# Expert phases of the MoE: the split of low-part weight work between Pool and Vector, and the PSUM-bank waits of the scatter steps

A Trainium2 kernel in raw Bass, reviewed for correctness before it was run.

## The reference

~~~python
import jax, jax.numpy as jnp
from jax import lax
import numpy as np
D_MODEL = 2048
BATCH = 1
SEQ = 256
DEPTH = 2
CHUNK = 64
Q_BLOCK = 128
MLA_HEADS = 8
MLA_Q_RANK = 512
MLA_KV_RANK = 512
MLA_NOPE = 128
MLA_ROPE = 64
MLA_V = 128
ROPE_THETA = 10000.0
GLA_HEADS = 4
GLA_DK = 128
GLA_DV = 256
GLA_GATE_RANK = 16
GLA_GATE_NORM = 16.0
SGU_BLOCK = 128
SGU_DFF = 2 * D_MODEL
SGU_HALF = SGU_DFF // 2
SGU_GROUPS = 16
SGU_GROUP_DIM = SGU_HALF // SGU_GROUPS
N_EXPERTS = 16
N_GROUPS = 4
EXPERTS_PER_GROUP = N_EXPERTS // N_GROUPS
GROUP_SCORE_K = 2
TOP_K = 2
D_EXPERT = 512
ALPHA = (2.0 * DEPTH) ** 0.25
BETA = (8.0 * DEPTH) ** -0.25
EPS = 1e-6
N_EVEN = (DEPTH + 1) // 2
N_ODD = DEPTH // 2
EVEN_WIDTHS = (MLA_Q_RANK, MLA_KV_RANK, MLA_ROPE,
               GLA_HEADS * GLA_DK, GLA_HEADS * GLA_DK, GLA_HEADS * GLA_DV,
               GLA_GATE_RANK, GLA_HEADS * GLA_DV)
EVEN_SPLITS = tuple(int(c) for c in np.cumsum(EVEN_WIDTHS)[:-1])
EVEN_IN = int(sum(EVEN_WIDTHS))
MIX_WIDTH = MLA_HEADS * MLA_V + GLA_HEADS * GLA_DV
kernel_name = "hybrid_mla_gla_gmlp_groupmoe_deepnorm"
def layer_norm(x, g, b):
    xf = x.astype(jnp.float32)
    mu = jnp.mean(xf, -1, keepdims=True)
    var = jnp.mean(jnp.square(xf - mu), -1, keepdims=True)
    return ((xf - mu) * lax.rsqrt(var + EPS) * g + b).astype(x.dtype)
def rms_norm(x, g):
    xf = x.astype(jnp.float32)
    return (xf * lax.rsqrt(jnp.mean(jnp.square(xf), -1, keepdims=True) + EPS) * g).astype(x.dtype)
def rope_tables(positions):
    inv = 1.0 / (ROPE_THETA ** (jnp.arange(0, MLA_ROPE, 2, dtype=jnp.float32) / MLA_ROPE))
    ang = positions.astype(jnp.float32)[..., None] * inv
    return jnp.cos(ang), jnp.sin(ang)
def apply_rope(x, cos, sin):
    x1, x2 = jnp.split(x.astype(jnp.float32), 2, axis=-1)
    return jnp.concatenate([x1 * cos - x2 * sin, x2 * cos + x1 * sin], -1).astype(x.dtype)
def mla(c_q, c_kv, k_rope, g_q, g_kv, w_uq, w_ukv, cos, sin):
    B, S, _ = c_q.shape
    q = jnp.einsum('bsr,rhd->bshd', rms_norm(c_q, g_q), w_uq)
    q_nope = q[..., :MLA_NOPE]
    q_rot = apply_rope(q[..., MLA_NOPE:], cos[:, :, None], sin[:, :, None])
    kv = jnp.einsum('bsr,rhd->bshd', rms_norm(c_kv, g_kv), w_ukv)
    k_nope, v = kv[..., :MLA_NOPE], kv[..., MLA_NOPE:]
    k_rot = apply_rope(k_rope, cos, sin)
    scale = (MLA_NOPE + MLA_ROPE) ** -0.5
    n_blk = S // Q_BLOCK
    qn = q_nope.reshape(B, n_blk, Q_BLOCK, MLA_HEADS, MLA_NOPE).transpose(1, 0, 2, 3, 4)
    qr = q_rot.reshape(B, n_blk, Q_BLOCK, MLA_HEADS, MLA_ROPE).transpose(1, 0, 2, 3, 4)
    key_chunk = jnp.arange(S) // CHUNK
    def block(args):
        i, qn_b, qr_b = args
        s = (jnp.einsum('bqhd,bkhd->bhqk', qn_b, k_nope)
             + jnp.einsum('bqhd,bkd->bhqk', qr_b, k_rot)).astype(jnp.float32) * scale
        q_chunk = (i * Q_BLOCK + jnp.arange(Q_BLOCK)) // CHUNK
        mask = key_chunk[None, :] <= q_chunk[:, None]
        p = jax.nn.softmax(jnp.where(mask, s, -jnp.inf), axis=-1).astype(v.dtype)
        return jnp.einsum('bhqk,bkhd->bqhd', p, v)
    o = lax.map(block, (jnp.arange(n_blk), qn, qr))
    return o.transpose(1, 0, 2, 3, 4).reshape(B, S, MLA_HEADS * MLA_V)
def gla(q, k, v, gate_lr, g_out, w_gk2, b_gk2, g_norm):
    B, S, _ = q.shape
    nc = S // CHUNK
    log_g = jax.nn.log_sigmoid((gate_lr @ w_gk2 + b_gk2).astype(jnp.float32)) / GLA_GATE_NORM
    qh = q.astype(jnp.float32).reshape(B, nc, CHUNK, GLA_HEADS, GLA_DK) * GLA_DK ** -0.5
    kh = k.astype(jnp.float32).reshape(B, nc, CHUNK, GLA_HEADS, GLA_DK)
    vh = v.astype(jnp.float32).reshape(B, nc, CHUNK, GLA_HEADS, GLA_DV)
    cum = jnp.cumsum(log_g.reshape(B, nc, CHUNK, GLA_HEADS, GLA_DK), axis=2)
    cum_end = cum[:, :, -1]
    k_dec = kh * jnp.exp(cum_end[:, :, None] - cum)
    upd = jnp.einsum('bclhk,bclhv->bchkv', k_dec, vh)
    decay = jnp.exp(cum_end)
    def step(state, inp):
        d, u = inp
        state = d[..., None] * state + u
        return state, state
    init = jnp.zeros((B, GLA_HEADS, GLA_DK, GLA_DV), jnp.float32)
    _, states = lax.scan(step, init, (decay.transpose(1, 0, 2, 3), upd.transpose(1, 0, 2, 3, 4)))
    o = jnp.einsum('bclhk,cbhkv->bclhv', qh, states)
    o = o.reshape(B, S, GLA_HEADS, GLA_DV).astype(q.dtype)
    o = rms_norm(o, g_norm) * jax.nn.silu(g_out.reshape(B, S, GLA_HEADS, GLA_DV))
    return o.reshape(B, S, GLA_HEADS * GLA_DV)
def spatial_gating(h, ln_g, ln_b, w_s, b_s):
    B, S, _ = h.shape
    u, v = h[..., :SGU_HALF], h[..., SGU_HALF:]
    v = layer_norm(v, ln_g, ln_b)
    nb = S // SGU_BLOCK
    vb = v.reshape(B, nb, SGU_BLOCK, SGU_GROUPS, SGU_GROUP_DIM)
    pos_chunk = jnp.arange(SGU_BLOCK) // CHUNK
    mask = pos_chunk[None, :] <= pos_chunk[:, None]
    w = jnp.where(mask[None], w_s, jnp.zeros_like(w_s))
    mixed = jnp.einsum('gij,bnjgc->bnigc', w, vb) + b_s.T[None, None, :, :, None]
    return u * mixed.reshape(B, S, SGU_HALF)
def grouped_moe(x, router_w, router_b, w_gate, w_up, w_down):
    B, S, D = x.shape
    t = x.reshape(B * S, D)
    scores = jax.nn.sigmoid((t @ router_w).astype(jnp.float32))
    biased = scores + router_b.astype(jnp.float32)
    grp = biased.reshape(-1, N_GROUPS, EXPERTS_PER_GROUP)
    grp_score = lax.top_k(grp, GROUP_SCORE_K)[0].sum(-1)
    best = jnp.argmax(grp_score, axis=-1)
    in_grp = jnp.repeat(jax.nn.one_hot(best, N_GROUPS, dtype=jnp.bool_), EXPERTS_PER_GROUP, axis=-1)
    _, idx = lax.top_k(jnp.where(in_grp, biased, -jnp.inf), TOP_K)
    gate = jnp.take_along_axis(scores, idx, axis=1)
    gate = gate / jnp.sum(gate, -1, keepdims=True)
    combine = jnp.einsum('tk,tke->te', gate, jax.nn.one_hot(idx, N_EXPERTS, dtype=jnp.float32)).astype(t.dtype)
    y = jnp.zeros_like(t)
    for e in range(N_EXPERTS):
        h = jax.nn.silu(t @ w_gate[e]) * (t @ w_up[e])
        y = y + combine[:, e:e + 1] * (h @ w_down[e])
    return y.reshape(B, S, D)
def setup_inputs(seed: int = 0) -> dict:
    key = jax.random.key(seed)
    ks = iter(jax.random.split(key, 32))
    nrm = lambda shape, s: jax.random.normal(next(ks), shape, jnp.float32) * s
    gain = lambda shape: 1.0 + nrm(shape, 0.02)
    offset = jax.random.randint(next(ks), (BATCH, 1), 0, 1024, jnp.int32) * CHUNK
    return {
        "x": nrm((BATCH, SEQ, D_MODEL), 1.0),
        "positions": offset + jnp.arange(SEQ, dtype=jnp.int32)[None, :],
        "ev_w_in": nrm((N_EVEN, D_MODEL, EVEN_IN), D_MODEL ** -0.5),
        "ev_q_norm": gain((N_EVEN, MLA_Q_RANK)),
        "ev_kv_norm": gain((N_EVEN, MLA_KV_RANK)),
        "ev_w_uq": nrm((N_EVEN, MLA_Q_RANK, MLA_HEADS, MLA_NOPE + MLA_ROPE), MLA_Q_RANK ** -0.5),
        "ev_w_ukv": nrm((N_EVEN, MLA_KV_RANK, MLA_HEADS, MLA_NOPE + MLA_V), MLA_KV_RANK ** -0.5),
        "ev_w_gk2": nrm((N_EVEN, GLA_GATE_RANK, GLA_HEADS * GLA_DK), GLA_GATE_RANK ** -0.5),
        "ev_b_gk2": nrm((N_EVEN, GLA_HEADS * GLA_DK), 0.1),
        "ev_gla_norm": gain((N_EVEN, GLA_DV)),
        "ev_w_out": nrm((N_EVEN, MIX_WIDTH, D_MODEL), MIX_WIDTH ** -0.5 * BETA),
        "od_w_in": nrm((N_ODD, D_MODEL, SGU_DFF), D_MODEL ** -0.5),
        "od_sgu_ln_g": gain((N_ODD, SGU_HALF)),
        "od_sgu_ln_b": nrm((N_ODD, SGU_HALF), 0.02),
        "od_w_s": nrm((N_ODD, SGU_GROUPS, SGU_BLOCK, SGU_BLOCK), SGU_BLOCK ** -0.5),
        "od_b_s": gain((N_ODD, SGU_GROUPS, SGU_BLOCK)),
        "od_w_out": nrm((N_ODD, SGU_HALF, D_MODEL), SGU_HALF ** -0.5 * BETA),
        "ln_mix_g": gain((DEPTH, D_MODEL)),
        "ln_mix_b": nrm((DEPTH, D_MODEL), 0.02),
        "ln_ffn_g": gain((DEPTH, D_MODEL)),
        "ln_ffn_b": nrm((DEPTH, D_MODEL), 0.02),
        "router_w": nrm((D_MODEL, N_EXPERTS), D_MODEL ** -0.5),
        "router_b": nrm((N_EXPERTS,), 0.01),
        "moe_w_gate": nrm((DEPTH, N_EXPERTS, D_MODEL, D_EXPERT), D_MODEL ** -0.5),
        "moe_w_up": nrm((DEPTH, N_EXPERTS, D_MODEL, D_EXPERT), D_MODEL ** -0.5),
        "moe_w_down": nrm((DEPTH, N_EXPERTS, D_EXPERT, D_MODEL), D_EXPERT ** -0.5 * BETA),
    }
def reference(x, positions, ev_w_in, ev_q_norm, ev_kv_norm, ev_w_uq, ev_w_ukv, ev_w_gk2,
              ev_b_gk2, ev_gla_norm, ev_w_out, od_w_in, od_sgu_ln_g, od_sgu_ln_b, od_w_s,
              od_b_s, od_w_out, ln_mix_g, ln_mix_b, ln_ffn_g, ln_ffn_b, router_w, router_b,
              moe_w_gate, moe_w_up, moe_w_down):
    cos, sin = rope_tables(positions)
    for i in range(DEPTH):
        j = i // 2
        if i % 2 == 0:
            h = x @ ev_w_in[j]
            c_q, c_kv, k_r, g_q, g_k, g_v, g_lr, g_o = jnp.split(h, EVEN_SPLITS, axis=-1)
            o_a = mla(c_q, c_kv, k_r, ev_q_norm[j], ev_kv_norm[j], ev_w_uq[j], ev_w_ukv[j], cos, sin)
            o_b = gla(g_q, g_k, g_v, g_lr, g_o, ev_w_gk2[j], ev_b_gk2[j], ev_gla_norm[j])
            mix = jnp.concatenate([o_a, o_b], axis=-1) @ ev_w_out[j]
        else:
            h = jax.nn.gelu(x @ od_w_in[j])
            mix = spatial_gating(h, od_sgu_ln_g[j], od_sgu_ln_b[j], od_w_s[j], od_b_s[j]) @ od_w_out[j]
        x = layer_norm(ALPHA * x + mix, ln_mix_g[i], ln_mix_b[i])
        ffn = grouped_moe(x, router_w, router_b, moe_w_gate[i], moe_w_up[i], moe_w_down[i])
        x = layer_norm(ALPHA * x + ffn, ln_ffn_g[i], ln_ffn_b[i])
    return x
_drawn_inputs = setup_inputs
def setup_inputs(seed=0):
    import zlib
    import numpy as np
    out = dict(_drawn_inputs(seed))
    spreads = {}
    factors = {'ev_q_norm': 8.0,
     'ev_kv_norm': 8.0,
     'ev_gla_norm': 8.0,
     'od_sgu_ln_g': 8.0,
     'od_sgu_ln_b': 16.099,
     'od_b_s': 18.724}
    for name, (base, spread) in spreads.items():
        noise = np.random.default_rng([zlib.crc32(name.encode()), seed]).standard_normal(out[name].shape)
        drawn = base * np.exp(spread * noise) if base else spread * noise
        out[name] = __import__('jax').numpy.asarray(drawn.astype(out[name].dtype))
    for name, factor in factors.items():
        out[name] = (out[name] * factor).astype(out[name].dtype)
    return out
~~~

## The kernel before

This version deadlocked:

~~~text
DeadlockException: Deadlock detected!
simulate(): machine quiescent with 15 timeline(s) still parked — deadlock:
  core 0 I-13584: parked on SemWait { wait: SyncWait { sync_type: semaphore, id: 175, ant_name: Some("used_hi"), wait_mode: sem_ge_imm, wait_value: Some(43), wait_reg: None }, receive_overhead_ns: 4 }
  core 0 I-17683: parked on SemWait { wait: SyncWait { sync_type: semaphore, id: 197, ant_name: Some("scat_fill"), wait_mode: sem_ge_imm, wait_value: Some(23), wait_reg: None }, receive_overhead_ns: 7 }
  core 0 I-17685: parked on DeviceAcquire { device: Engine { engine: DVE, component: WAIT_STAGE }, role: OTHER, parts: DeviceParts { mask: 65535, mode: 0 } }
  core 0 I-17687: parked on DeviceAcquire { device: Engine { engine: DVE, component: WAIT_STAGE }, role: OTHER, parts: DeviceParts { mask: 65535, mode: 0 } }
  core 0 I-17689: parked on DeviceAcquire { device: Engine { engine: DVE, component: WAIT_STAGE }, role: OTHER, parts: DeviceParts { mask: 65535, mode: 0 } }
  core 0 I-17691: parked on DeviceAcquire { device: Engine { engine: DVE, component: WAIT_STAGE }, role: OTHER, parts: DeviceParts { mask: 65535, mode: 0 } }
  core 0 I-17693: parked on DeviceAcquire { device: Engine { engine: DVE, component: WAIT_STAGE }, role: OTHER, parts: DeviceParts { mask: 65535, mode: 0 } }
  core 0 I-17695: parked on DeviceAcquire { device: Engine { engine: DVE, component: WAIT_STAGE }, role: OTHER, parts: DeviceParts { mask: 65535, mode: 0 } }
[cut]
~~~

Parts that the change does not touch are left out, as marked.

~~~python
from contextlib import ExitStack
import numpy as np
import concourse.bass as bass
from concourse import mybir
ALU = mybir.AluOpType
ACT = mybir.ActivationFunctionType
AX_X = mybir.AxisListType.X
F32 = mybir.dt.float32
F32R = mybir.dt.float32r
I32 = mybir.dt.int32
P = 128
D = 2048
SEQ = 256
TT = SEQ // P
KT = D // P
NB = 512
NBLK = D // NB
DEPTH = 2
CHUNK = 64
HEADS, NOPE, ROPE, VD = 8, 128, 64, 128
HALF = ROPE // 2
RANK = 512
GH, GDK, GDV, GRANK = 4, 128, 256, 16
W_IN = 4176
CQ, CKV, KR, GQ, GK, GV, LR, GO = 0, 512, 1024, 1088, 1600, 2112, 3136, 3152
GROUPS = 16
NEXP, NGRP, EPG, DEXP = 16, 4, 4, 512
CAP = 64
NQUAD = NEXP // 4
ROUNDS = SEQ // CAP
HOT = NEXP
ALPHA = (2.0 * DEPTH) ** 0.25
EPS = 1e-6
BIG = 3.0e38
FAR = 4096.0
C2PI_A, C2PI_B = 6.28125, 0.0019350051879882812
C2PI_C = 2 * np.pi - C2PI_A - C2PI_B
PI_IN = 3.1415925
ROUND = 12582912.0
# ... lines 40 to 45 left out
SB_END = SB_MOE1 + 3 * (NEXP + 1)
N_ATT_BLOCKS = 2
PHASES = (("gate", 0), ("up", 0), ("gate", 1), ("down", 0), ("up", 1), ("gate", 2), ("down", 1), ("up", 2), ("gate", 3),
          ("down", 2), ("up", 3), ("down", 3))
HOT_PHASES = (("gate", 4), ("up", 4), ("down", 4))
PER_QUAD = 4 * len(PHASES)
POOL_UNITS = {"gate": (1,), "up": (1, 3), "down": (0, 3)}
T_IN0, T_OUT0, T_IN1, T_OUT1 = range(0, 32, 8)
def moe_phases(layer):
    return PHASES * NQUAD + (HOT_PHASES if layer else ())
def who_lows():
    who = ["vvvv"] * SB_MOE0
    for layer in range(DEPTH):
        for i, (kind, _) in enumerate(moe_phases(layer)):
            who.append("pppp" if i == 0 else "".join("p" if j in POOL_UNITS[kind] else "v" for j in range(4)))
        if layer == 0:
            who += ["pppp"] + ["vvvv"] * (8 + NBLK - 1)
    assert len(who) == SB_END
    return who
LOWS = who_lows()
LOW_COUNT = {}
_n = {"v": 0, "p": 0}
for _sb, _row in enumerate(LOWS):
    for _j, _who in enumerate(_row):
        _n[_who] += 1
# ... lines 71 to 75 left out
OVER_PE = ([("xg", q) for q in range(8)] + ["slots"] + [(w, j) for w in ("gate", "up") for j in range(4)]
           + ["gateT", "upT"] + [(w, n) for n in range(4) for w in ("down", "sum")])
OVER_ACT = ([("xg", q) for q in range(8)] + ["slots"] + [(w, j) for w in ("gate", "up") for j in range(4)]
            + ["gate_out", "silu", "hT"] + [(w, n) for n in range(4) for w in ("down", "y")])
OVER_DVE = (["ranked", "placed"] + [("xg", q) for q in range(8)] + ["weight"] + [(w, j) for w in ("gate", "up") for j in range(4)]
            + ["up_out", "product", "hT"] + [(w, n) for n in range(4) for w in ("down", "y", "sum")])
CONST = {}
# ... lines 83 to 87 left out
CW = _at
# ... lines 89 to 106 left out
FILLS = (
# ... lines 108 to 123 left out
FILL_AT = {(n, i): k for k, (n, i, _) in enumerate(FILLS)}
EMPTIED = {}
# ... lines 126 to 128 left out
def build(nc, A, out):
    with ExitStack() as ctx:
        def sem(name):
            return ctx.enter_context(nc.semaphore(name))
# ... lines 133 to 144 left out
        X = sb("X", [P, TT, D])
# ... lines 146 to 168 left out
        H = sb("H", [P, TT, W_IN], offset=b_at)
# ... lines 170 to 233 left out
        UV = over("UV", [P, TT, 2 * D], o4)
        U, V = UV[:, :, 0:D], UV[:, :, D:2 * D]
# ... lines 236 to 245 left out
        bank = [ctx.enter_context(nc.psum_tensor(f"bank{i}", [P, NB], F32)) for i in range(8)]
# ... lines 247 to 282 left out
        def ge(eng, s, value):
            if not (isinstance(value, int) and value <= 0):
                eng.wait_ge(s, value)
        class Chain:
# ... lines 287 to 291 left out
            def wait(self):
                self.eng.wait_ge(self.s, self.n)
        w_in0, w_in1, w_out0, w_out1 = A["ev_w_in"], A["od_w_in"], A["ev_w_out"], A["od_w_out"]
        w_att = A["att_w"]
        out_v = out.rearrange("b (a p) d -> p (b a) d", p=P)
        x_v = A["x"].rearrange("b (a p) d -> p (b a) d", p=P)
        pos_v = A["positions"].rearrange("b (a p) -> p (b a)", p=P)
        def land(j, n=NB, h=0):
            return w_land[:, 4 * h + j, 0:4 * n].rearrange("p (c n) -> p c n", c=4)
        def hi(j, n=NB):
            return w_hi[:, j, 0:4 * n].rearrange("p (c n) -> p c n", c=4)
        def lo(j, h, n=NB):
            return w_lo[:, 4 * h + j, 0:4 * n].rearrange("p (c n) -> p c n", c=4)
        def wait_low(eng, sb, j):
            eng.wait_ge(lo_done_p if LOWS[sb][j] == "p" else lo_done_v, LOW_COUNT[(sb, j)])
        def unit(w, b, j):
            return w[bass.ds(b, 1), j].rearrange("o p n -> (o p) n")
        def moe_src(layer, e, part, j):
            return unit(A[("moe_w_gate", "moe_w_up", "moe_w_down")[part]][layer], e, j)
        def over_quads(eng, body):
            body(0, True, False)
            with eng.Fori(1, NQUAD - 1) as q:
                body(q, False, False)
            body(NQUAD - 1, False, True)
        class Units:
            def __init__(self, layer):
                self.layer, self.sb0 = layer, (SB_MOE0, SB_MOE1)[layer]
            def sb(self, ph):
                return self.sb0 + len(PHASES) + ph
            def unit(self, q, ph, j):
                return 4 * self.sb0 + PER_QUAD * q + 4 * ph + j + 1
            def high_used(self, q, ph, j):
                return PER_QUAD * (NQUAD * self.layer + q) + 4 * ph + j + 1
            def landed(self, q, ph, j):
                return landed[ph % 2][j], 16 * (landing(self.sb0 + ph) + 1 + len(PHASES) // 2 * q)
            def by_pool(self, ph, j):
                return LOWS[self.sb(ph)][j] == "p"
            def low(self, q, ph, j):
                if isinstance(q, int):
                    k = (self.sb0 + len(PHASES) * q + ph, j)
                    return (lo_done_p if LOWS[k[0]][j] == "p" else lo_done_v), LOW_COUNT[k]
                n = "".join(LOWS[self.sb0 + len(PHASES):self.sb0 + 2 * len(PHASES)]).count("p")
                k = (self.sb(ph), j)
                if LOWS[k[0]][j] == "p":
                    return lo_done_p, n * q + (LOW_COUNT[k] - n)
                return lo_done_v, (PER_QUAD - n) * q + (LOW_COUNT[k] - PER_QUAD + n)
        def phases_of(layer, last):
            return PHASES + (HOT_PHASES if last and layer else ())
        block = ctx.enter_context(nc.Block())
        @block.sync
        def _(sp):
            sp.dma_start(const[:], A["const"]).then_inc(ident_in, 16)
            def load(h, j, src, n=NB):
                sp.dma_start(w_land[:, 4 * h + j, 0:4 * n], src).then_inc(landed[h][j], 16)
            for j in range(4):
                sp.dma_start(x0T[:, 4 * j:4 * j + 4, :], A["xT"][:, 4 * j:4 * j + 4, :]).then_inc(xT_in[j], 16)
                load(0, j, unit(w_in0, 0, j))
            for j in range(4):
                load(1, j, unit(w_in0, 1, j))
            with sp.Fori(1, IN0_FULL // 2) as i:
                for h in range(2):
                    for j in range(4):
                        sp.wait_ge(used, 8 * i + (4 * h + j - 7))
                        load(h, j, unit(w_in0, 2 * i + h, j))
            sp.dma_start(X[:], x_v).then_inc(x_in, 16)
            for j in range(4):
                sp.wait_ge(used, 4 * (IN0_FULL - 2) + j + 1)
                load(0, j, A["ev_w_in_tail"][j], n=W_IN - IN0_FULL * NB)
            for b in range(2):
                for j in range(4):
                    if b == 0:
                        sp.wait_ge(used, 4 * IN0_FULL + j + 1)
                    else:
                        sp.wait_ge(att_filled, FILL_AT[(("z", 1), ("qr", 1), ("qn", 1), ("qn", 3))[j]] + 1)
                    if b == 0 and j == 0:
                        sp.dma_start(w_land[0:GRANK, 0, 0:NB], A["ev_w_gk2"][0]).then_inc(landed[0][0], 16)
                        sp.dma_start(w_land[GRANK:GRANK + 1, 0, 0:NB], A["ev_b_gk2"]).then_inc(bias_in, 16)
# ... lines 369 to 380 left out
            def experts(layer):
                U = Units(layer)
                def body(q, first, last):
                    hottest = None
                    if last and layer:
                        sp.wait_ge(flag_ready, layer + 1)
                        hottest = sp.value_load(flag[0:1, DEPTH:DEPTH + 1], min_val=0, max_val=NEXP - 1)
                    for ph, (kind, e) in enumerate(phases_of(layer, last)):
                        for j in range(4):
                            sp.wait_ge(used, U.unit(q, ph - 2, j))
# ... lines 391 to 393 left out
            def overflow(layer):
                sp.wait_ge(flag_ready, layer + 1)
                many = sp.value_load(flag[0:1, layer:layer + 1])
                with sp.If(many > CAP):
                    sp.wait_ge(used, 4 * ((SB_MOE0, SB_MOE1)[layer] + len(moe_phases(layer))))
                    for r in range(1, ROUNDS):
                        with sp.Fori(0, NEXP) as e:
                            base = len(OVER_PE) * NEXP * (r - 1)
                            for part, kind in enumerate(("gate", "up", "down")):
                                for j in range(4):
                                    before = (kind, j - 1) if j else ("slots", ("gate", 3), ("up", 3))[part]
                                    sp.wait_ge(over_pe[layer], len(OVER_PE) * e + (base + OVER_PE.index(before) + 1))
                                    sp.dma_start(w_land[:, 0, :], moe_src(layer, e, part, j)) \
                                        .then_inc(over_landed[layer], 16)
# ... lines 408 to 422 left out
        def _(pool):
# ... lines 424 to 441 left out
            def experts(layer):
                U = Units(layer)
# ... lines 444 to 448 left out
                def places(q, first_expert, n):
                    Q = NQUAD * layer + q
# ... lines 451 to 460 left out
                    ins.then_inc(place_r_ready, 1)
                def body(q, first, last):
                    for ph, (kind, e) in enumerate(phases_of(layer, last)):
                        if ph == len(PHASES) - 1 and not last:
                            places(q, 4 * q + 4, 4)
                        elif ph == len(PHASES) - 1 and layer:
                            places(q, HOT, 1)
                        for j in range(4):
                            if U.by_pool(ph, j) and not (first and ph == 0):
                                low(q, ph, j)
                over_quads(pool, body)
            def moe(layer):
# ... lines 473 to 483 left out
                with pool.If(many > CAP):
                    pool.wait_ge(over_dve[layer], len(OVER_DVE) * NEXP * (ROUNDS - 1))
                pool.wait_ge(h_done, (NEXP, 2 * NEXP + 1)[layer])
                load_rows(A["ln_ffn_g"][layer:layer + 1], A["ln_ffn_b"][layer:layer + 1], (1, 4)[layer])
# ... lines 488 to 499 left out
        def _(pe):
# ... lines 501 to 513 left out
            def gemm_unit(sb, pair, j, n=NB, low=None):
                if low is not None:
                    pe.wait_ge(lo_done_v, low)
                else:
# ... lines 518 to 526 left out
            def gemm_block(sb, pair, n=NB, low=None):
                for j in range(4):
                    gemm_unit(sb, pair, j, n, low and low(j))
            def first_block(sb, t0, src, ready, after_first=lambda: None):
                transposes(t0, 0, src, ready)
                after_first()
# ... lines 533 to 543 left out
            with pe.Fori(1, IN0_FULL // 2) as i:
                for p in range(2):
                    pe.wait_ge(gemm_out_a, 2 * i + p - 1)
                    pe.wait_ge(gemm_out_v, 2 * i + p - 1)
                    gemm_block(2 * i + p, p, low=lambda j: 8 * i + (4 * p + j + 1))
            pe.wait_ge(gemm_out_a, IN0_FULL - 1)
            pe.wait_ge(gemm_out_v, IN0_FULL - 1)
# ... lines 551 to 690 left out
            for i in range(4):
# ... lines 692 to 699 left out
                end(ins)
            def out_projection(sb0, ev0, t0, src, ready, after_first=lambda: None):
                first_block(sb0, t0, src, ready, after_first)
                for b in range(1, NBLK):
# ... lines 704 to 706 left out
            out_projection(SB_OUT0, IN0_FULL + 1, T_OUT0,
                           lambda a, t: H[:, a, (GV, 0)[t // 8] + t % 8 * P:(GV, 0)[t // 8] + t % 8 * P + P],
                           lambda q, a: emptied("o", 3 if q >= 2 else 0))
            def route_tokens(layer):
                if layer == 0:
# ... lines 712 to 719 left out
                for g in range(8):
# ... lines 721 to 727 left out
                    ins.then_inc(r_filled, 1)
                    if g >= 3 and a:
                        logits(q - 1)
                logits(3).then_inc(logits_done, 1)
# ... lines 732 to 758 left out
            def experts(layer):
                U = Units(layer)
# ... lines 761 to 763 left out
                def body(q, first, last):
                    Q = NQUAD * layer + q
                    def slots(e):
                        E = 4 * Q + e
# ... lines 768 to 784 left out
                    def scatter(e, n, gathered):
                        E = 4 * Q + e
                        pe.wait_ge(y_lo_done, 4 * E + n + 1)
                        ge(pe, xg_out_h, gathered)
                        ge(pe, xg_out_l, gathered)
                        for a in range(TT):
                            k = 2 * n + a
# ... lines 792 to 795 left out
                    def high_pass(ph, j, dst, cols, start):
                        pe.wait_ge(hi_done, U.unit(q, ph, j))
                        for c in range(4):
                            ins = pe.matmul(dst[:], cols(c), hi(j)[:, c, :], start=start and c == 0, stop=False)
                        ins.then_inc(used_hi, 1)
                    def low_pass(ph, j, dst, cols, stop):
                        pe.wait_ge(*U.low(q, ph, j))
                        for c in range(4):
                            ins = pe.matmul(dst[:], cols(c), lo(j, ph % 2)[:, c, :], start=False, stop=stop and c == 3)
                        ins.then_inc(used, 1)
                    def up_gate(ph, e, dst, after_second, after_low):
                        for j in range(5):
                            if j < 4:
                                high_pass(ph, j, dst, lambda c: xg[j // 2][:, (4 * j + c) % 8, e % 4, :], j == 0)
                            if j == 1:
                                after_second()
                            if j:
                                low_pass(ph, j - 1, dst, lambda c: xg[(j - 1) // 2][:, (4 * j - 4 + c) % 8, e % 4, :], j == 4)
                            if j == 1:
                                after_low()
                    for ph, (kind, e) in enumerate(phases_of(layer, last)):
                        E, fresh, final = 4 * Q + e, e in (0, 4), e in (3, 4)
                        gathered = 8 * (Q + (2 if e >= 3 and not (last and not layer) else 1))
                        if e == 4:
                            gathered = 8 * (Q + 2)
                        if kind == "gate":
                            if fresh:
                                pe.wait_ge(xg_out_h, 8 * (Q + e // 4 + 1))
                                pe.wait_ge(xg_out_l, 8 * (Q + e // 4 + 1))
                            ge(pe, gate_out, E)
                            def tail():
                                if fresh and (not first or e):
                                    scatter(e - 1, 3, 8 * (Q + e // 4 + 1))
                            up_gate(ph, e, bank[0], tail, lambda: slots(e) if fresh else fold_up(e - 1))
                        elif kind == "up":
                            pe.wait_ge(slots_out, E + 1)
                            ge(pe, up_out, E)
                            up_gate(ph, e, bank[1], lambda: None if fresh else scatter(e - 1, 3, gathered),
                                    lambda: fold_gate(e) if fresh else None)
                        else:
                            if final:
                                pe.wait_ge(gate_out, E + 1)
                                pe.wait_ge(acc_done, 8 * E)
                                n = 4 if not last else 1 if layer and e == 3 else 0
                                if n:
                                    pe.wait_ge(place_r_ready, Q + 2)
                                    gather(Q + 1, n, range(2))
                                fold_up(e)
                                if n:
                                    gather(Q + 1, n, range(2, 8))
                            pe.wait_ge(hT_lo_done, E + 1)
                            pe.wait_ge(slots_out, E + 1)
                            for n in range(4):
                                ge(pe, y_lo_done, 4 * E + n - 1)
                                high_pass(ph, n, bank[3 + n % 2], lambda c: hT[:, c, :], True)
                                low_pass(ph, n, bank[3 + n % 2], lambda c: hT[:, c, :], True)
                                if n:
                                    scatter(e, n - 1, gathered)
                                if n == 0 and not final:
                                    fold_gate(e + 1)
                                if n == 1 and not final:
                                    slots(e + 1)
                            if final and last and e == (3, 4)[layer]:
                                scatter(e, 3, gathered)
                over_quads(pe, body)
            def overflow(layer):
                P_, A_, V_ = over_pe[layer], over_act[layer], over_dve[layer]
                for r in range(1, ROUNDS):
                    with pe.Fori(0, NEXP) as e:
                        def after(s, steps, name, rounds=0):
                            pe.wait_ge(s, len(steps) * e + (len(steps) * NEXP * (r - 1) + steps.index(name) + 1))
                        after(V_, OVER_DVE, "placed")
                        for q in range(8):
                            if q:
# ... lines 870 to 885 left out
                        after(V_, OVER_DVE, ("xg", 7))
                        def both(dst, name, cols, first, last):
                            after(V_, OVER_DVE, name)
                            for c in range(4):
                                pe.matmul(dst[:], cols(c), hi(0)[:, c, :], start=first and c == 0, stop=False)
                                ins = pe.matmul(dst[:], cols(c), lo(0, 0)[:, c, :], start=False, stop=last and c == 3)
                            ins.then_inc(P_, 1)
                        for k, kind in enumerate(("gate", "up")):
                            for j in range(4):
                                both(bank[k], (kind, j), lambda c: xg[j // 2][:, (4 * j + c) % 8, 0, :], j == 0, j == 3)
                        for k, (src, s, steps, name) in enumerate(((gate_s, A_, OVER_ACT, "gate_out"),
                                                                   (up_s, V_, OVER_DVE, "up_out"))):
# ... lines 898 to 904 left out
                        for n in range(4):
                            both(bank[3], ("down", n), lambda c: hT[:, c, :], True, True)
                            after(V_, OVER_DVE, ("y", n))
                            for a in range(TT):
# ... lines 909 to 922 left out
            moe(0)
            first_block(SB_IN1, T_IN1, lambda a, t: X[:, a, t * P:(t + 1) * P],
                        lambda q, a: pe.wait_ge(x_ready, 8 + 2 * q + a + 1))
            gemm_block(SB_IN1 + 1, 1)
            pe.wait_ge(ws_in, 32)
# ... lines 928 to 951 left out
            def last_gate():
                gate(3)
                pe.wait_ge(gemm_out_a, IN0_FULL + 1 + 16)
            out_projection(SB_OUT1, IN0_FULL + 1 + 8, T_OUT1, lambda a, t: U[:, a, t * P:(t + 1) * P],
                           lambda q, a: pe.wait_ge(sgu_out, 8 if q else 2), last_gate)
            moe(1)
        @block.scalar
        def _(act):
# ... lines 960 to 972 left out
            def first_block(sb, t0, done=0):
# ... lines 974 to 979 left out
                for g in range(4, 8):
                    transposed(t0, g)
            def layer_norm(k, after=lambda m: None):
                act.wait_ge(ln_recip, k + 1)
                act.activation(rstd, inv_var, ACT.Sqrt).then_inc(ln_root, 1)
# ... lines 985 to 1102 left out
            def experts(layer):
                U = Units(layer)
                tokens_out(NQUAD * layer, 4, range(8))
                def body(q, first, last):
                    Q = NQUAD * layer + q
                    phases = phases_of(layer, last)
                    def cast(ph, j):
                        act.wait_ge(*U.landed(q, ph, j))
# ... lines 1111 to 1117 left out
                    def silu(e):
                        E = 4 * Q + e
# ... lines 1120 to 1123 left out
                    def slots(e):
                        E = 4 * Q + e
# ... lines 1126 to 1131 left out
                    def y_out(ph, e, n):
                        act.wait_ge(used, U.unit(q, ph, n))
                        ge(act, scat_fill, 8 * (4 * Q + e) + 2 * n - 2)
                        act.copy(y_hi[:, n % 2, :], bank[3 + n % 2][:]).then_inc(y_hi_done, 1)
                    for ph, (kind, e) in enumerate(phases):
                        fresh, final = e in (0, 4), e in (3, 4)
                        def ahead(js):
                            if not last or ph + 1 < len(phases):
                                for j in js:
                                    cast(ph + 1, j)
                        if kind == "gate":
                            ahead([0, 1])
                            if fresh:
                                slots(e)
                            else:
# ... lines 1147 to 1149 left out
                        elif kind == "up":
                            ahead([0, 1])
                            if fresh:
                                silu(e)
                            ahead([2, 3])
                        else:
                            if final:
                                n = 4 if not last else 1 if layer and e == 3 else 0
                                if n:
                                    tokens_out(Q + 1, n, range(4))
# ... lines 1160 to 1165 left out
                            ahead([1])
                            if not final:
                                silu(e + 1)
                            y_out(ph, e, 2)
                            if not final:
                                slots(e + 1)
                            ahead([2])
# ... lines 1173 to 1175 left out
            def overflow(layer):
                P_, A_, V_ = over_pe[layer], over_act[layer], over_dve[layer]
                for r in range(1, ROUNDS):
                    with act.Fori(0, NEXP) as e:
                        def after(s, steps, name):
                            act.wait_ge(s, len(steps) * e + (len(steps) * NEXP * (r - 1) + steps.index(name) + 1))
                        def cast(k):
                            act.wait_ge(over_landed[layer], 16 * 12 * e + (16 * 12 * NEXP * (r - 1) + 16 * k + 16))
# ... lines 1184 to 1203 left out
            def moe(layer):
# ... lines 1205 to 1210 left out
                def high(k):
                    n, a = k // TT, k % TT
                    act.wait_ge(x_ready, 16 * layer + k + 1)
                    act.copy(x_hi[:, a, n * NB:(n + 1) * NB], X[:, a, n * NB:(n + 1) * NB]).then_inc(x_high, 1)
                layer_norm((0, 3)[layer], lambda m: transposed_out(m - 3) if m >= 3 else None)
                high(0)
                for g in (5, 6, 7):
# ... lines 1218 to 1234 left out
                if layer == 0:
                    split(SB_IN1, js=[0, 1])
                layer_norm((1, 4)[layer], lambda m: transposed(T_IN1, m - 3) if layer == 0 and m >= 3 else None)
            moe(0)
            split(SB_IN1, js=[2, 3])
# ... lines 1240 to 1271 left out
        def _(dve):
# ... lines 1273 to 1295 left out
            def block_stats(x, a, n):
                chain(dve.bn_stats(stats[:, a, n, :], x[:, a, n * NB:(n + 1) * NB]))
            def layer_norm(k, x, signal, after=lambda m: None):
                chain.wait()
                for a in range(TT):
# ... lines 1301 to 1572 left out
                    step(dve.tensor_scalar(work, cnt, best, None, ALU.is_equal))
                    step(dve.tensor_tensor(work, work, cst("sixteen"), ALU.mult))
                    step(dve.tensor_reduce(number, work, AX_X, ALU.max))
                    step(dve.tensor_scalar(onehot, work, number, None, ALU.is_equal))
                    step(dve.tensor_scalar(number, number, -1.0, float(NEXP), ALU.mult, ALU.add))
                    step(dve.tensor_copy(flag[:, DEPTH:DEPTH + 1], number))
                    step(dve.scalar_tensor_tensor(left, onehot, -float(CAP), cnt, ALU.mult, ALU.add))
                    one_of = onehot.unsqueeze(1).to_broadcast([P, TT, NEXP])
                    for x in (rank, comb):
                        step(dve.tensor_tensor(r12, x[:, :, 0:NEXP], one_of, ALU.mult))
                        step(dve.tensor_reduce(x[:, :, HOT:HOT + 1], r12, AX_X, ALU.add))
                    mine = rank[:, :, HOT:HOT + 1]
                    step(dve.tensor_scalar(mine, mine, -float(CAP), None, ALU.add))
                    step(dve.tensor_scalar(m, mine, 0.0, FAR, ALU.is_ge, ALU.mult))
                    step(dve.tensor_scalar(m2, mine, float(CAP), None, ALU.is_lt))
                    step(dve.tensor_tensor(m, m, m2, ALU.mult))
                    step(dve.tensor_tensor(r13, one_of, m.to_broadcast([P, TT, NEXP]), ALU.mult))
                    step(dve.tensor_tensor(rank[:, :, 0:NEXP], rank[:, :, 0:NEXP], r13, ALU.add))
                    counted = left
                step(dve.tensor_reduce(flagf[:, layer:layer + 1], counted, AX_X, ALU.max))
                dve.tensor_copy(flag[:, layer:layer + 1], flagf[:, layer:layer + 1]).then_inc(flag_ready, 1)
            def tokens_out(Q, n, groups):
                for q in groups:
                    dve.wait_ge(xg_fill_l, 8 * Q + q + 1)
                    dve.tensor_copy(xg[q // 4][:, 2 * q % 8:2 * q % 8 + 2, 0:n, CAP:2 * CAP],
                                    bank[(6, 7)[q % 2]][:].rearrange("p (c e s) -> p c e s", c=2, e=4)[:, :, 0:n, :]) \
                        .then_inc(xg_out_l, 1)
            def experts(layer):
                U = Units(layer)
                tokens_out(NQUAD * layer, 4, range(8))
                counts(layer)
                def body(q, first, last):
                    Q = NQUAD * layer + q
                    phases = phases_of(layer, last)
                    def low(ph, js):
                        for j in js:
                            if not U.by_pool(ph, j) and not (first and ph == 0) and (not last or ph < len(phases)):
                                dve.wait_ge(hi_done, U.unit(q, ph, j))
                                k = 4 * (ph % 2) + j
                                dve.tensor_tensor(w_lo[:, k, :], w_land[:, k, :], w_hi[:, j, :], ALU.subtract) \
                                    .then_inc(lo_done_v, 1)
                    def weights(e):
                        ge(dve, acc_done, 8 * (4 * Q + e))
                        src = comb[:, :, HOT:HOT + 1] if e else comb[:, :, bass.ds(4 * q, 4)]
                        dve.tensor_copy(weight[:, 0:1 if e else 4, :], src.rearrange("p a e -> p e a")) \
                            .then_inc(weight_ready, 1)
                        dve.wait_ge(weight_ready, Q + e // 4 + 1)
                        if first:
                            dve.wait_ge(x_scaled, layer + 1)
                    def up_copy(ph):
                        dve.wait_ge(used, U.unit(q, ph, 3))
                        dve.tensor_copy(up_s[:], bank[1][:]).then_inc(up_out, 1)
                    def product(e):
                        E = 4 * Q + e
                        dve.wait_ge(up_folded, E + 1)
                        dve.wait_ge(silu_done, E + 1)
                        dve.tensor_tensor(hid[:], gsil[:], bank[2][:, 4 * CAP:8 * CAP].rearrange("p (c s) -> p c s", c=4),
                                          ALU.mult).then_inc(h_done, 1)
                    def hidden(e):
                        dve.wait_ge(hT_hi_done, 4 * Q + e + 1)
                        dve.tensor_tensor(hT[:, :, CAP:2 * CAP], hid[:], hT[:, :, 0:CAP], ALU.subtract) \
                            .then_inc(hT_lo_done, 1)
                    def y_out(e, n):
                        dve.wait_ge(y_hi_done, 4 * (4 * Q + e) + n + 1)
                        dve.tensor_tensor(y_lo[:, n % 2, :], bank[3 + n % 2][:], y_hi[:, n % 2, :], ALU.subtract) \
                            .then_inc(y_lo_done, 1)
                    def add(e, n):
                        E = 4 * Q + e
                        ge(dve, acc_done, 8 * E + 2 * n - 6)
                        for a in range(TT):
                            k = 2 * n + a
                            dve.wait_ge(scat_fill, 8 * E + k + 1)
                            v = X[:, a, n * NB:(n + 1) * NB]
                            dve.scalar_tensor_tensor(v, bank[5 + k % 3][:], weight[:, e % 4, a:a + 1], v, ALU.mult, ALU.add) \
                                .then_inc(acc_done, 1)
                    def statistics(e, n):
                        dve.wait_ge(acc_done, 8 * (4 * Q + e) + 2 * n + 2)
                        for a in range(TT):
                            block_stats(X, a, n)
                    for ph, (kind, e) in enumerate(phases):
                        fresh, final = e in (0, 4), e in (3, 4)
                        if kind == "gate":
                            if not fresh:
                                up_copy(ph - 1)
                            low(ph, [3])
                            if not fresh:
                                product(e - 1)
                            elif e or not first:
                                add(e - 1, 3)
                            low(ph + 1, [0])
                            if not fresh:
                                hidden(e - 1)
                            low(ph + 1, [1, 2])
                        elif kind == "up":
                            low(ph, [3])
                            if not fresh:
                                add(e - 1, 3)
                            low(ph + 1, [0, 1, 2])
                        else:
                            very_last = last and e == (3, 4)[layer]
                            if final:
                                n = 4 if not last else 1 if layer and e == 3 else 0
                                up_copy(ph - 1)
                                if n:
# ... lines 1677 to 1681 left out
                                if n:
                                    tokens_out(Q + 1, n, [6, 7])
                            if fresh:
                                weights(e)
                            low(ph, [3])
# ... lines 1687 to 1704 left out
            def overflow(layer):
                P_, A_, V_ = over_pe[layer], over_act[layer], over_dve[layer]
                for r in range(1, ROUNDS):
                    with dve.Fori(0, NEXP) as e:
                        def after(s, steps, name):
                            dve.wait_ge(s, len(steps) * e + (len(steps) * NEXP * (r - 1) + steps.index(name) + 1))
                        dve.tensor_scalar(cur[:, :, 0:1], rank[:, :, bass.ds(e, 1)], -float(r * CAP), None, ALU.add) \
                            .then_inc(V_, 1)
# ... lines 1713 to 1749 left out
            def moe(layer):
# ... lines 1751 to 1761 left out
                with dve.If(many > CAP):
                    dve.wait_ge(acc_done, total)
                    overflow(layer)
                    steps = len(OVER_DVE) * NEXP * (ROUNDS - 1)
                    dve.wait_ge(over_dve[layer], steps)
                    for n in range(NBLK):
# ... lines 1768 to 1771 left out
                dve.sem_inc(moe_over, 1)
                layer_norm((1, 4)[layer], X, x_ready, lambda m: transposed(T_IN1, m - 3) if layer == 0 and m >= 3
                           else None)
            moe(0)
# ... lines 1776 to 1812 left out
_INS = ["x", "positions", "ev_w_in", "ev_q_norm", "ev_kv_norm", "ev_w_uq", "ev_w_ukv", "ev_w_gk2", "ev_b_gk2",
        "ev_gla_norm", "ev_w_out", "od_w_in", "od_sgu_ln_g", "od_sgu_ln_b", "od_w_s", "od_b_s", "od_w_out",
        "ln_mix_g", "ln_mix_b", "ln_ffn_g", "ln_ffn_b", "router_w", "router_b", "moe_w_gate", "moe_w_up", "moe_w_down"]
def blocks(w, rows=None):
    t = w.reshape(KT, P, -1, NB)
    if rows is not None:
        t = t[list(rows)]
    return t.reshape(4, 4, P, -1, NB).transpose(3, 0, 2, 1, 4).reshape(-1, 4, P, 4 * NB)
# ... lines 1821 to 1840 left out
def kernel(**inputs):
# ... lines 1842 to 1845 left out
    for name, a in {**laid_out(inputs), "const": constants()}.items():
        a = np.ascontiguousarray(a)
        arrays[f"in_{name}"] = a
        A[name] = nc.dram_tensor(f"in_{name}", a.shape, mybir.dt.from_np(a.dtype), kind="ExternalInput").ap()
    out = nc.dram_tensor("out_x", (1, SEQ, D), F32, kind="ExternalOutput").ap()
# ... lines 1851 to 1854 left out
~~~

## The change

The MoE runs gate, up and down phases of neighbouring experts interleaved, with each weight split into a high part and a low part, and the low parts shared between Pool and Vector by phase kind. The change takes the owner of each low part directly from the phase kind, so that the extra phases for the hottest expert follow the same table as the rest. The scatter issued inside an up phase now waits only for the current quad's token gather, since the next quad's gather is issued later, in the down phase. Vector's helper tests the phase range before it looks up the owner.

~~~diff
--- before.py
+++ after.py
@@ -324,9 +324,9 @@
                 return PER_QUAD * (NQUAD * self.layer + q) + 4 * ph + j + 1
             def landed(self, q, ph, j):
                 return landed[ph % 2][j], 16 * (landing(self.sb0 + ph) + 1 + len(PHASES) // 2 * q)
             def by_pool(self, ph, j):
-                return LOWS[self.sb(ph)][j] == "p"
+                return j in POOL_UNITS[(PHASES + HOT_PHASES)[ph][0]]
             def low(self, q, ph, j):
                 if isinstance(q, int):
                     k = (self.sb0 + len(PHASES) * q + ph, j)
                     return (lo_done_p if LOWS[k[0]][j] == "p" else lo_done_v), LOW_COUNT[k]
@@ -829,9 +829,9 @@
                             up_gate(ph, e, bank[0], tail, lambda: slots(e) if fresh else fold_up(e - 1))
                         elif kind == "up":
                             pe.wait_ge(slots_out, E + 1)
                             ge(pe, up_out, E)
-                            up_gate(ph, e, bank[1], lambda: None if fresh else scatter(e - 1, 3, gathered),
+                            up_gate(ph, e, bank[1], lambda: None if fresh else scatter(e - 1, 3, 8 * (Q + 1)),
                                     lambda: fold_gate(e) if fresh else None)
                         else:
                             if final:
                                 pe.wait_ge(gate_out, E + 1)
@@ -1605,9 +1605,9 @@
                     Q = NQUAD * layer + q
                     phases = phases_of(layer, last)
                     def low(ph, js):
                         for j in js:
-                            if not U.by_pool(ph, j) and not (first and ph == 0) and (not last or ph < len(phases)):
+                            if (not last or ph < len(phases)) and not (first and ph == 0) and not U.by_pool(ph, j):
                                 dve.wait_ge(hi_done, U.unit(q, ph, j))
                                 k = 4 * (ph % 2) + j
                                 dve.tensor_tensor(w_lo[:, k, :], w_land[:, k, :], w_hi[:, j, :], ALU.subtract) \
                                     .then_inc(lo_done_v, 1)
~~~

## The check

The check is the build for the chip, then a run in the instruction-level simulator with its race detector on. The run must end, and the outputs must be finite and agree with the reference within bounds. The ways it can end:

A. it passes
B. a data race: two accesses to the same memory (SBUF, PSUM or DRAM) that nothing orders, a PSUM bank conflict among them
C. a semaphore race: a wait that different increments can meet, or an increment or clear that is not ordered with a wait and can change what the wait sees
D. deadlock or hang: instructions wait on each other for ever, whether the build finds the cycle, the simulator stops, or the run times out
E. NaN or inf turns up in an output or on the way
F. wrong values: finite, but they differ from the reference by more than the check allows
G. a read of memory that was never written or still holds another tile's data, or an access out of bounds
H. the build refuses the kernel: no space, an operand or instruction that the hardware rules do not allow, or a check of the builder such as low-precision accumulation
I. the chip stops the program with an error

## The review, before the run

**The earlier stop.** Vector waited for `scat_fill` 23, which is `8 * E + k + 1` with E=2, k=6, so it was in `add(2, 3)`. The `used_hi` wait of 43 is `4 * ph + j + 1` with ph=10, j=2, which is `("up", 3)`. PE was therefore in the up phase of expert 3, inside `scatter(2, 3, gathered)` with `gathered = 8 * (Q + 2)`. That count is reached only after `gather(Q + 1, ...)`, which PE issues in `("down", 3)`, one phase later. PE was waiting on its own later work.

**The new bound.** `8 * (Q + 1)` is already met at every up phase, because the fresh gate waits for both `xg_out_h` and `xg_out_l` at that value. `scatter(2, 3)` writes `bank[5 + k % 3]` for k=6,7, so banks 5 and 6. The next gather comes after `pe.wait_ge(acc_done, 8 * E)` with E=4Q+3, so every add of expert 2 has left those banks. Scatters in down 3 keep `8 * (Q + 2)`, and by then that gather has been issued. In layer 0's last quad n=0 and `gathered` falls back to `8 * (Q + 1)`. Fresh up phases (e=0, 4) do not scatter.

**Down 3, first reached now.** PE runs gather 0-1, `fold_up(3)`, gather 2-7, then waits for `hT_lo_done`. Vector runs `up_copy`, the product (which needs `up_folded` and the earlier `silu(3)`), then the residual of hT. ACT copies groups 0-3 out first. No cycle appears if ACT finishes its other groups before `ahead([0])`, whose cast waits for PE's down pass. Those six ACT lines are not shown. Pool's `places` precedes its low parts of phase 11, and its own waits are not shown.

**Owner of the low parts.** PE's `U.low` takes counts from `LOWS` and `LOW_COUNT`. The old `by_pool` read `LOWS[sb0 + 12 + ph]`. At ph=14 that is `("gate", 1)` with Pool units (1,), while PE expects `("down", 4)` with (0, 3). The new lookup gives (0, 3). At ph=12 of a quad that is not last it gives gate, which is also phase 0 of the next quad. Among the MoE rows, the all-Pool row exists only at the first phase of a layer, and both users exclude it with `first and ph == 0`.

**Counts.** A regular quad has 4·1 + 4·2 + 4·2 = 20 Pool units and 28 Vector units. `n * q + (LOW_COUNT[k] - n)` matches at q=1 and q=2. Vector issues its parts in phase and unit order.

**Index range.** `PHASES + HOT_PHASES` has 15 entries. Vector can ask for `ph + 1 = 15` in layer 1's last body, but the range test now comes first. In layer 0's last quad ph=12 is refused by the same test, and SB_IN1 belongs to Pool.

**Quad boundary.** `scatter(e - 1, 3, ...)` moves to the gate tail. Vector does `low(0, [3])` before `add(-1, 3)`. The cast it needs depends on `used_hi` of phase 11, which is complete by then. Weight column `-1 % 4 = 3` survives until `weights(0)`, which waits for `acc_done`.

**Hot phases.** E=32 and `xg_out` reaches 72 = `8 * (Q + 2)` with Q=7. `place_r_ready` reaches 9. `weights(4)` waits for 256 adds, the last of them made in gate 4.

**Buffers.** A `w_land` reload waits for `used` of phase ph-2, which follows the low subtraction. The next reuse of `w_lo` follows that load, its cast and `hi_done`. Tokens of Q+1 overwrite `xg` only after gather matmuls that follow every read by up 3 in PE order. `y_hi` reuse is guarded by `scat_fill`.

**Numerics and build.** No arithmetic, dtype or shape changes. The earlier version already built and ran.

**Least trust.** The final down phase, the dynamic quads and the hot expert are newly reached, with parts of ACT, Vector and `places` hidden. A second wait cycle, or a race on `rank` or the place buffer, could remain there.

A 0.66, B 0.09, C 0.02, D 0.13, E 0.01, F 0.05, G 0.02, H 0.01, I 0.01

Forecast: A

## The result

The version passed the check.

## Why

**The stop of the earlier version.** Vector waited for `scat_fill` 23. By `8 * E + k + 1` that is E=2, k=6, the first add of `add(2, 3)`. Another timeline waited for `used_hi` 43. By `high_used` that is ph=10, j=2, in the phase `("up", 3)`.

PE's order in that phase is `high_pass` 0, `high_pass` 1, `scatter(2, 3, ...)`, `low_pass` 0, then `high_pass` 2. PE's order in the next phase, `("down", 3)`, starts with the waits that precede `gather(Q + 1, n, range(2))`. The scatter therefore stands before the gather.

With the old `gathered = 8 * (Q + 2)`, here 16, the scatter needed tokens that ACT and Vector copy out only after that gather has filled the banks. PE waited for its own later instruction. PE's own line is not in the printed part of the message, but the two values fit this place.

**The new bound.** `scatter(e - 1, 3, 8 * (Q + 1))` asks for a count that the fresh gate of the same quad has already waited for on both `xg_out_h` and `xg_out_l`. That wait cannot block in any quad. It still covers what shares the banks: scatter writes `bank[5 + k % 3]`, so k=6 and k=7 use banks 5 and 6, and the low parts of the gathered tokens leave through banks 6 and 7.

In the other direction, `pe.wait_ge(acc_done, 8 * E)` before the next gather holds it until the adds of expert 2 are done. Scatters in down 3 keep `8 * (Q + 2)` wherever a next gather is issued, and that gather stands earlier in PE's order. Lowering that bound as well would remove the explicit wait for the banks to be emptied (not run).

**The owner of the low parts.** PE takes semaphore and count from `LOWS` and `LOW_COUNT`, so Pool and Vector must split the units the same way. At ph=14 the old lookup read row `sb0 + 26`, a `("gate", 1)` row with Pool unit 1. PE expects `("down", 4)` with Pool units 0 and 3.

By the visible counts, Pool would have signalled once in that phase where PE needs two signals. PE's wait for unit 0 would also have been met by Pool's unit 1. The earlier run stopped long before this phase, so that outcome is not run. `j in POOL_UNITS[(PHASES + HOT_PHASES)[ph][0]]` gives units 0 and 3. At ph=12 of a quad that is not last it gives the gate row, which is also right for phase 0 of the next quad.

**The range test.** The combined list has 15 entries. Looking up ph=15 would fail while the kernel is built, so testing `ph < len(phases)` first matters if a hidden call asks for it. The visible calls reach 14 at most.

**What the evidence does not settle.** The edits were run together, and no run separates them. The regular quads and the hot phases are unconditional and were passed. Nothing printed shows whether the `overflow` branches were taken. The hidden lines of `places`, of ACT's final down phase and of Vector's down phase are vouched for only by the pass.

## On a chip

The Trainium skill's page "PSUM — Partial Sum Buffer" says that two engines in one bank and quadrant at once raise an error and can give wrong data, so the waits around banks 5 to 7 must also hold under a chip's timing. The code orders the scatters and gathers there by semaphores, not by durations. No chip run is shown.

## The review in hindsight

The forecast was right. The deciding step was turning the two parked values into places in the code and then comparing two positions on PE: the scatter in up 3 and the gather in `("down", 3)`, "one phase later". From there it checked that the new bound was already met at the fresh gate, and that `acc_done` still kept the next gather off the banks. It also checked the owner lookup at ph=14 and at ph=12, which serves both as the next quad's first phase and as the hot gate.

One statement went further than the code shown: "Vector can ask for `ph + 1 = 15` in layer 1's last body". The visible `ph + 1` calls stand in the gate and up branches, and the last of these is ph=13. Only the left-out part of the down branch could ask for 15. The conclusion that the range test comes first does not depend on it.

The review found the old mismatch at ph=14 but did not carry it on to its effect. One Pool signal where PE counts two would have made that edit necessary as well, not only tidier.

## What to carry to other kernels

When a wait count stands for work of a later stage, find on the waiting engine itself the instruction that starts that work, and check that it comes before the wait. A deadlock message can give the place if the parked values are solved for their loop indices. Where one engine's counts come from a table and other engines decide from a lookup who does the work, compare the two at the last, irregular phases too, because a first stop can hide a mismatch further on.
